# A change to a kernel

A Trainium2 kernel in raw Bass. Each change is traced through the code before it is run; then its result is given, and at the end why.

## The inputs

From the reference program:

~~~python
D_MODEL = 1024
BATCH = 1
SEQ = 256
DEPTH = 2
N_MIXERS = 4
RMS_EPS = 1e-6
HEAD_DIM = 64
N_BUCKETS = 32
MAX_DISTANCE = 1024
N_BIAS_HEADS = D_MODEL // HEAD_DIM
POOL_WINDOWS = (2, 4, 8, 16)
N_POOL_GROUPS = len(POOL_WINDOWS)
POOL_GROUP = D_MODEL // N_POOL_GROUPS
DIL_PAIRS = ((128, 1), (512, 4), (2048, 16))
DIL_HEADS = D_MODEL // HEAD_DIM
DIFF_HEADS = D_MODEL // (2 * HEAD_DIM)
Q_BLOCK = 128
GQA_Q_HEADS = D_MODEL // HEAD_DIM
GQA_KV_HEADS = 4
GQA_WINDOW = 128
D_FF = 7 * D_MODEL // 2
N_EXPERTS = 8
TOP_K = 2
kernel_name = "hybrid_interleaved_encoder"
_drawn_inputs = setup_inputs
def setup_inputs(seed: int = 0) -> dict:
    key = jax.random.key(seed)
    ks = jax.random.split(key, 24)
    f32 = jnp.float32
    def nrm(k, shape, scale):
        return jax.random.normal(k, shape, f32) * scale
    n_a = len(range(0, DEPTH, N_MIXERS))
    n_b = len(range(1, DEPTH, N_MIXERS))
    n_c = len(range(2, DEPTH, N_MIXERS))
    n_d = len(range(3, DEPTH, N_MIXERS))
    n_f = len(range(0, DEPTH, 2))
    n_m = len(range(1, DEPTH, 2))
    D = D_MODEL
    n_dil = len(DIL_PAIRS)
    gqa_cols = (GQA_Q_HEADS + 2 * GQA_KV_HEADS) * HEAD_DIM
    return {
        "x": nrm(ks[0], (BATCH, SEQ, D), 1.0),
        "rel_bias": nrm(ks[1], (N_BUCKETS, N_BIAS_HEADS), 0.5),
        "norm_mix": 1.0 + nrm(ks[2], (DEPTH, D), 0.1),
        "norm_ffn": 1.0 + nrm(ks[3], (DEPTH, D), 0.1),
        "norm_final": 1.0 + nrm(ks[4], (D,), 0.1),
        "a_w_in": nrm(ks[5], (n_a, D, D), D ** -0.5),
        "a_w_group": nrm(ks[6], (n_a, N_POOL_GROUPS, POOL_GROUP, POOL_GROUP), POOL_GROUP ** -0.5),
        "a_scale": 1.0 + nrm(ks[7], (n_a, D), 0.1),
        "a_w_out": nrm(ks[8], (n_a, D, D), D ** -0.5),
        "b_w_in": nrm(ks[9], (n_b, D, n_dil * 3 * DIL_HEADS * HEAD_DIM), D ** -0.5),
        "b_w_out": nrm(ks[10], (n_b, DIL_HEADS * HEAD_DIM, D), (DIL_HEADS * HEAD_DIM) ** -0.5),
        "c_w_in": nrm(ks[11], (n_c, D, 3 * D), D ** -0.5),
        "c_lambda": nrm(ks[12], (n_c, 4, HEAD_DIM), 0.1),
        "c_subln": 1.0 + nrm(ks[13], (n_c, 2 * HEAD_DIM), 0.1),
        "c_w_out": nrm(ks[14], (n_c, D, D), D ** -0.5),
        "d_w_in": nrm(ks[15], (n_d, D, gqa_cols), D ** -0.5),
        "d_sink": nrm(ks[16], (n_d, GQA_Q_HEADS), 1.0),
        "d_w_out": nrm(ks[17], (n_d, GQA_Q_HEADS * HEAD_DIM, D), (GQA_Q_HEADS * HEAD_DIM) ** -0.5),
        "f_w_gate_up": nrm(ks[18], (n_f, D, 2 * D_FF), D ** -0.5),
        "f_w_down": nrm(ks[19], (n_f, D_FF, D), D_FF ** -0.5),
        "m_router": nrm(ks[20], (n_m, D, N_EXPERTS), D ** -0.5),
        "m_w_gate_up": nrm(ks[21], (n_m, N_EXPERTS, D, 2 * D_FF), D ** -0.5),
        "m_w_down": nrm(ks[22], (n_m, N_EXPERTS, D_FF, D), D_FF ** -0.5),
    }
def setup_inputs(seed=0):
    import zlib
    import numpy as np
    out = dict(_drawn_inputs(seed))
    spreads = {}
    factors = {}
    for name, (base, spread) in spreads.items():
        noise = np.random.default_rng([zlib.crc32(name.encode()), seed]).standard_normal(out[name].shape)
        drawn = base * np.exp(spread * noise) if base else spread * noise
        out[name] = __import__('jax').numpy.asarray(drawn.astype(out[name].dtype))
    for name, factor in factors.items():
        out[name] = (out[name] * factor).astype(out[name].dtype)
    return out
~~~

## The kernel

This version passes the check below. Parts that the changes do not touch are left out, as marked.

~~~python
import functools
from contextlib import ExitStack
# ... lines 3 to 10 stand in the diff
S = 256
NT = S // P
KD = D // P
FF = 3584
KF = FF // P
SLABS = FF // 512
HD = 64
HEADS = 16
HH = HEADS // 2
E = 8
CAP = 128
HALF_CAP = 64
LOW = 4
OVER = 4
ITEMS = E + OVER
EPS = 1e-6
SHIFT = 1000.0
BIG = 1.0e30
ALU = mybir.AluOpType
ACT = mybir.ActivationFunctionType
F32 = mybir.dt.float32
F32R = mybir.dt.float32r
I32 = mybir.dt.int32
U32 = mybir.dt.uint32
T_IN = 0
T_GROUP = 4
T_OUT = 5
T_FFN = 9
DOWN = 4 * SLABS
DT = KF // 4
FFN_TILES = DOWN + 2 * DT
T_ATT = T_FFN + FFN_TILES
HALF_TILES = 20
T_MOE = T_ATT + 2 * HALF_TILES
PAIRS0 = SLABS * NT
PAIRS = SLABS // 2
SINGLE = 8 * PAIRS
RANK_OF_SLOT = (-1, 0, LOW, 1, LOW + 1, 2, LOW + 2, 3)
def count(i, per, plus=0):
    if isinstance(i, int):
        return i * per + plus
    register, step, first = i
    return register * (step * per) + (first * per + plus)
def one(i):
    return slice(i, i + 1) if isinstance(i, int) else bass.ds(count(i, 1), 1)
def after(i):
    return i + 1 if isinstance(i, int) else (i[0], i[1], i[2] + 1)
def encoder(nc, x_in, rel_bias, gains_t, norm_ffn, norm_final, a_w_in, a_w_group, a_scale, a_w_out,
            b_w_in, b_w_out, f_w_gate_up, f_w_down, m_router, m_w_gate_up, m_w_down,
            c_ident, c_pool, c_bucket, c_band, c_class, c_tri, c_iota, c_tab, c_dump, out):
    with ExitStack() as ctx:
        sem = lambda name: ctx.enter_context(nc.semaphore(name))
        psum = lambda name: ctx.enter_context(nc.psum_tensor(name, [P, 512], F32))
        arena_bytes = (nc.sbuf_usable_end - nc.sbuf_base - 64) // 64 * 64
        arena = ctx.enter_context(nc.sbuf_tensor("arena", [P, arena_bytes // 4], F32))
        top = [nc.sbuf_base - arena_bytes]
        limit = nc.sbuf_base
        def place(name, shape, dt, parts=P):
            n = 4
            for s in shape:
                n *= s
            t = nc.alloc_sbuf_tensor_at(name, [parts] + list(shape), dt, offset=top[0])
            top[0] += (n + 31) // 32 * 32
            assert top[0] <= limit, (name, top[0] - limit)
            return t
        at_raw = top[0]
        raw = place("raw", [RAW, 2048], F32)
        top[0] = at_raw
        wlo = place("wlo", [RAW, 2048], F32R)
        whi = place("whi", [HI, 2048], F32R)
        x = place("x", [NT, D], F32)
        at_gain = top[0]
        gain = place("gain", [2, D], F32)
        end_gain, top[0] = top[0], at_gain
        biasrev = place("biasrev", [2, 2, 2, S], F32)
        assert top[0] <= end_gain
        top[0] = end_gain
        gainT = place("gainT", [4, KD], F32)
        at_xT = top[0]
        xTh = place("xTh", [KD, S], F32R)
# ... lines 91 to 187 left out
        raw_full = [sem(f"raw_full{i}") for i in range(RAW)]
        over_full = [sem(f"over_full{i}") for i in range(OVER_RAW)]
        hi_done, lo_done, tile_used = sem("hi_done"), sem("lo_done"), sem("tile_used")
# ... lines 191 to 233 left out
        def ffn_tile(gate_up, down, t):
# ... lines 235 to 238 left out
            n, kh = divmod(t - DOWN, DT)
            return down[kh * 512:kh * 512 + 512, n * 512:n * 512 + 512]
        def expert_tile(gate_up, down, t, by_half):
# ... lines 242 to 250 left out
            if by_half:
                h, qn = divmod(t - DOWN, DT)
# ... lines 253 to 255 left out
        def tile_source(t):
            if t < T_GROUP:
                return a_w_in[0][t % 2 * 512:t % 2 * 512 + 512, t // 2 * 512:t // 2 * 512 + 512]
            if t < T_FFN:
                t -= T_OUT
                return a_w_out[0][t % 2 * 512:t % 2 * 512 + 512, t // 2 * 512:t // 2 * 512 + 512]
            if t < T_ATT:
                return ffn_tile(f_w_gate_up[0], f_w_down[0], t - T_FFN)
# ... lines 264 to 274 left out
        def slots(t, item=0):
            if isinstance(item, int):
                t += item * FFN_TILES
                return t % RAW, t % HI
            return (t - T_MOE) % OVER_RAW, (t - T_MOE) % HI
        def full_count(t, item):
            if isinstance(item, int):
                t += item * FFN_TILES
                return raw_full[t % RAW], 16 * ((t - 1) // RAW + 1)
# ... lines 284 to 290 left out
        def make_hi(act, t, item=0):
            r, h = slots(t, item)
            act.wait_ge(*full_count(t, item))
            if t >= HI:
                act.wait_ge(tile_used, used_count(t, item, HI))
# ... lines 296 to 305 left out
        def wblk_backward(t, b, item=0):
            r, h = slots(t, item)
            return backward(whi, h * 2048 + b * 512, HI * 2048), backward(wlo, r * 2048 + b * 512, RAW * 2048)
# ... lines 309 to 320 left out
        def _(sp):
# ... lines 322 to 328 left out
            def load(t):
                if t >= RAW:
                    sp.wait_ge(tile_used, t - RAW + 1)
# ... lines 332 to 338 left out
            def load_expert(t, n, e, by_half=False):
# ... lines 340 to 342 left out
                sp.wait_ge(tile_used, used_count(t_all, n, RAW if isinstance(n, int) else OVER_RAW))
# ... lines 344 to 458 left out
        def _(pe):
# ... lines 460 to 472 left out
            def dense(t0, xh, xl, kbs, banks, after=(), amid=None):
                done = 0
                for n, ks in enumerate(kbs):
# ... lines 476 to 483 left out
                    mm.then_inc(tile_used, 1)
# ... lines 485 to 502 left out
            mm.then_inc(tile_used, 1)
# ... lines 504 to 508 left out
            mm.then_inc(tile_used, 1)
# ... lines 510 to 525 left out
            for g, bank in enumerate((G, U, Y0, Y1)):
# ... lines 527 to 533 left out
                mm.then_inc(*((tile_used, 1) if g == 3 else (grp_psum, 1)))
            pe.wait_ge(grp_lo, 2)
            dense(T_OUT, yTh, yTl, KH, (T, X), [lambda: pe.wait_ge(grp_lo, 4)])
            dense(T_OUT + 2, yTh, yTl, KH, (Y0, Y1), [lambda: turn_x(1, 0)])
# ... lines 538 to 544 left out
            for j in range(SLABS):
                t = T_FFN + 4 * j
# ... lines 547 to 557 left out
            down = [range(4 * qn, 4 * qn + 4) for qn in range(DT)]
            acc = (Y0, Y1), (S0, S1)
            for n in range(2):
                for qn, ks in enumerate(down):
                    t = T_FFN + DOWN + DT * n + qn
# ... lines 563 to 571 left out
                    mm.then_inc(tile_used, 1)
                    if n == 0 and qn == 0:
                        turn_hidden(SLABS - 1, NT, lambda tb: dh[:, tb], NT * SLABS)
                    if n == 1 and qn == DT - 2:
# ... lines 576 to 582 left out
            for half in range(2):
# ... lines 584 to 607 left out
                for s in range(9):
# ... lines 609 to 619 left out
                    for kh in range(2):
# ... lines 621 to 636 left out
                        mm.then_inc(tile_used, 1)
# ... lines 638 to 678 left out
                project(0, 1, [3]).then_inc(tile_used, 1)
# ... lines 680 to 682 left out
                project(1, 0, [3]).then_inc(tile_used, 1)
# ... lines 684 to 740 left out
            def blocks_of(t, by_half):
# ... lines 742 to 746 left out
                if by_half:
                    h, qn = divmod(t - DOWN, DT)
                    return [(h, b, 4 * qn + b, qn == DT - 1 and b == 3) for b in range(4)]
                qn = t - DOWN
                return [(s, 2 * b + s, 2 * qn + b, qn == 2 * DT - 1 and b == 1) for s in range(2) for b in range(2)]
# ... lines 752 to 760 left out
            def full_item(n, k, amid=lambda g: None, late=lambda: None, before_down=lambda: None):
                def product(t, xh, xl, banks):
# ... lines 763 to 766 left out
                    mm.then_inc(tile_used, 1)
# ... lines 768 to 798 left out
                for qn in range(2 * DT):
# ... lines 800 to 805 left out
            def half_item(n, k, amid=lambda g: None, late=lambda: None, by_half=False, before_down=lambda: None):
                def product(t, xs, banks):
# ... lines 808 to 812 left out
                    mm.then_inc(tile_used, 1)
# ... lines 814 to 847 left out
                for t in range(DOWN, FFN_TILES):
                    slab = (t - DOWN) % DT if by_half else (t - DOWN) // 2
                    if not by_half or t < DOWN + DT:
# ... lines 851 to 900 left out
        def _(act):
# ... lines 902 to 942 left out
            for n in range(2):
                ahead(2 * n)
                act.wait_ge(tile_used, 2 * n + 2)
# ... lines 946 to 956 left out
            for g, bank in enumerate((G, U, Y0, Y1)):
                if g < 3:
                    act.wait_ge(grp_psum, g + 1)
                else:
                    act.wait_ge(tile_used, T_GROUP + 1)
# ... lines 962 to 966 left out
            for t in range(T_GROUP, T_OUT + 3):
                ahead(t)
            cut_x(1, 0)
            ahead(T_OUT + 3)
# ... lines 971 to 974 left out
            for j in range(SLABS):
                t = T_FFN + 4 * j
                ahead(t)
                for tb in range(NT):
                    act.wait_ge(tile_used, t + 2)
# ... lines 980 to 990 left out
            for t in range(DOWN, FFN_TILES):
                ahead(T_FFN + t)
# ... lines 993 to 1003 left out
            for half in range(2):
# ... lines 1005 to 1011 left out
                for s in range(9):
# ... lines 1013 to 1016 left out
                    if s % 3 == 2:
                        act.wait_ge(tile_used, t0 + 2 * s + 2)
# ... lines 1019 to 1074 left out
            def y_scaled(n, summed, h):
                act.wait_ge(tile_used, count(n, FFN_TILES, T_MOE + FFN_TILES))
# ... lines 1077 to 1079 left out
            def y_split(n, h, tiles=FFN_TILES):
                act.wait_ge(tile_used, count(n, FFN_TILES, T_MOE + tiles))
# ... lines 1082 to 1085 left out
            def full_item(n, k, y_cut, late=lambda: None, alone=False, amid=lambda g: None):
# ... lines 1087 to 1090 left out
                def silu(j):
                    last_tile = 8 * (j // 2) + 4 if j < 2 * PAIRS else SINGLE + 2
                    act.wait_ge(tile_used, count(n, FFN_TILES, T_MOE + last_tile))
# ... lines 1094 to 1123 left out
            def half_item(n, k, y_cut, late=lambda: None, by_half=False, amid=lambda g: None):
# ... lines 1125 to 1128 left out
                def copy_gate(j):
                    last_tile = 8 * (j // 2) + 4 if j < 2 * PAIRS else SINGLE + 2
                    act.wait_ge(tile_used, count(n, FFN_TILES, T_MOE + last_tile))
# ... lines 1132 to 1134 left out
                def copy_up(j):
                    last_tile = 8 * (j // 2) + 8 if j < 2 * PAIRS else DOWN
                    act.wait_ge(tile_used, count(n, FFN_TILES, T_MOE + last_tile))
# ... lines 1138 to 1205 left out
            def last_split(h):
                if h == 0:
                    act.wait_ge(acc_done, 48 + 48 * LOW - 32)
                y_split(E - 1, h, DOWN + DT * h + DT)
# ... lines 1210 to 1213 left out
                        make_hi(act, T_MOE + t, (m, 1, E))
                    cut_tokens(count((m, 1, 0), 4, 2 * E + 2))
                    def over_amid(g):
                        if g == 0:
                            turned_sel(count((m, 1, 0), 1, 2))
                    def over_split(h):
                        if h == 0:
                            act.wait_ge(sc_psum, count((m, 1, 0), 2, 2))
                        y_split((m, 1, E), h)
                    full_item((m, 1, E), (m, 1, LOW), over_split, alone=True, amid=over_amid)
                with act.Else():
                    act.nop()
            root(4)
            act.wait_ge(rstd_done, 5)
            act.wait_ge(hn_done, 5)
            copy(hn[:, 1], hn[:, 1], out_ready[1], scale=rstd[:, 1:2])
        @block.vector
        def _(dve):
            links, sums = [0], [0]
            def link(ins):
                links[0] += 1
                ins.then_inc(chain, 1)
                dve.wait_ge(chain, links[0])
            def stats(n, between=lambda: None):
                link(nc.vector.tensor_tensor_reduce((hn, squares)[n >= 3][:, 0], x[:, 0], x[:, 0], 1.0, 0.0, ALU.mult, ALU.add,
                                                    accum_out=ss[:, 0:1]))
                dve.wait_ge(sq_done, n + 1)
                nc.vector.tensor_scalar(ms, ss, 1.0 / D, EPS, ALU.mult, ALU.add).then_inc(ms_done, 1)
                between()
                dve.wait_ge(std_done, n + 1)
                nc.vector.reciprocal(rstd, std).then_inc(rstd_done, 1)
                dve.wait_ge(rstd_done, n + 1)
            def lo(dst, src, hi, s):
                return nc.vector.tensor_tensor(dst, src, hi.bitcast(F32), ALU.subtract).then_inc(s, 1)
            def cut_x(n, kh):
                for b, bank in ((0, G), (1, U)) if kh == 0 else ((2, T), (3, X)):
                    dve.wait_ge(tx_hi, 4 * n + b + 1)
                    for kk in range(2):
                        kb = 2 * b + kk
                        last = nc.vector.scalar_tensor_tensor(xTl[:, kb], bank[:, kk * S:kk * S + S], gainT[:, n, kb:kb + 1],
                                                              xTh[:, kb].bitcast(F32), ALU.mult, ALU.subtract)
                    last.then_inc(tx_lo, 1)
            def ahead(t):
                make_lo(dve, t + CUT)
            def add_x(n, banks):
                for tb in range(NT):
                    sl = x[:, tb, n * 512:n * 512 + 512]
                    last = nc.vector.tensor_tensor(sl, banks[tb][:], sl, ALU.add)
                last.then_inc(x_sum, 1)
                sums[0] += 1
                dve.wait_ge(x_sum, sums[0])
            nc.vector.memset(yTh[:, 0:2].bitcast(F32), 0.0).then_inc(spare_zero, 1)
            cut_x(0, 0)
            for b in range(4):
                dve.wait_ge(*((first_hi, b + 1) if b < 3 else (hi_done, 1)))
                sl = slice(b * 512, b * 512 + 512)
                nc.vector.tensor_tensor(wlo[:, 0, sl], raw[:, 0, sl], whi[:, 0, sl].bitcast(F32),
                                        ALU.subtract).then_inc(*((first_lo, 1) if b < 3 else (lo_done, 1)))
            make_lo(dve, 1)
            cut_x(0, 1)
            make_lo(dve, 2)
            dve.wait_ge(x_in_done[0], 64)
            dve.wait_ge(x_in_done[1], 64)
            stats(0)
            for n in range(2):
                ahead(2 * n)
                dve.wait_ge(tile_used, 2 * n + 2)
                nc.vector.tensor_scalar(u[:, 1, n * 512:n * 512 + 512], ((U, Y1)[n])[:], rstd[:, 1:2], None,
                                        ALU.mult).then_inc(u_dve, 1)
                ahead(2 * n + 1)
            for b, bank in enumerate((T, X, S0, S1)):
                dve.wait_ge(mix_hi, b + 1)
                f = lambda t: t[:, 2 * b:2 * b + 2, :].rearrange("p k s -> p (k s)")
                lo(f(mixTl), bank[:], f(mixTh), mix_lo)
            for g, bank in enumerate((G, U, Y0, Y1)):
                dve.wait_ge(grp_hi, g + 1)
                for db in range(2):
                    last = nc.vector.scalar_tensor_tensor(
                        yTl[:, 2 * g + db], bank[:, db * S:db * S + S], scaleT[:, 2 * g + db:2 * g + db + 1],
                        yTh[:, 2 * g + db].bitcast(F32), ALU.mult, ALU.subtract)
                last.then_inc(grp_lo, 1)
            for t in range(T_GROUP, T_OUT + 2):
                ahead(t)
            add_x(0, (T, X))
            ahead(T_OUT + 2)
            cut_x(1, 0)
            dve.wait_ge(tile_used, T_FFN)
            add_x(1, (Y0, Y1))
            cut_x(1, 1)
            ahead(T_OUT + 3)
            stats(1)
            for j in range(SLABS):
                t = T_FFN + 4 * j
                ahead(t)
                ahead(t + 1)
                if j >= 1:
                    for tb in range(NT):
                        dve.wait_ge(ht_hi, NT * (j - 1) + tb + 1)
                        lo(dTl[:, 4 * j - 4:4 * j, tb], (T, X)[tb][:].rearrange("p (c t) -> p c t", c=4),
                           dTh[:, 4 * j - 4:4 * j, tb], ht_lo)
                ahead(t + 2)
                dve.wait_ge(tile_used, t + 4)
                for tb in range(NT):
                    dve.wait_ge(silu_done, NT * j + tb + 1)
                    if j >= 1:
                        dve.wait_ge(ht_psum, NT * j)
                    nc.vector.scalar_tensor_tensor(dh[:, tb], (U, S1)[tb][:], rstd[:, tb:tb + 1], dsilu[:, tb],
                                                   ALU.mult, ALU.mult).then_inc(h_ready, 1)
                ahead(t + 3)
            for t in range(DOWN, FFN_TILES):
                if t < FFN_TILES - 1:
                    ahead(T_FFN + t)
                if t == DOWN:
                    for tb in range(NT):
                        dve.wait_ge(ht_hi, NT * (SLABS - 1) + tb + 1)
                        lo(dTl[:, KF - 4:KF, tb], (T, X)[tb][:].rearrange("p (c t) -> p c t", c=4),
                           dTh[:, KF - 4:KF, tb], ht_lo)
                if t == DOWN + DT - 1:
                    add_x(0, (Y0, Y1))
                if t == FFN_TILES - 2:
                    cut_x(2, 0)
            dve.wait_ge(tile_used, T_ATT)
            add_x(1, (S0, S1))
            cut_x(2, 1)
            stats(2)
            for tb in range(NT):
                last = nc.vector.tensor_scalar(rdiag[:, tb], ident[:], rstd[:, tb:tb + 1], None, ALU.mult)
            last.then_inc(rdiag_done, 1)
            ahead(T_ATT - 1)
            dve.wait_ge(rt_hi, 1)
            lo(routl[:], router[:], routh[:], rt_lo)
            for half in range(2):
                t0 = T_ATT + half * HALF_TILES
                for s in range(9):
                    g, kind = divmod(s, 3)
                    if half == 0 and s == 0:
                        dve.wait_ge(rcols_psum, 1)
                        nc.vector.tensor_copy(rcols[:], S1[:, 0:S]).then_inc(rcols_done, 1)
                        dve.wait_ge(rcols_done, 1)
                    ahead(t0 + 2 * s)
                    if kind < 2:
                        dve.wait_ge(tile_used, t0 + 2 * s + 2)
                        for cb in range(4):
                            last = nc.vector.scalar_tensor_tensor((q, k)[kind][:, g, cb], sets[s % 2][cb][:, 0:S],
                                                                  (-0.125, 1.0)[kind], rcols[:], ALU.mult, ALU.mult)
                        last.then_inc(pj_dve, 1)
                    if s < 8:
                        ahead(t0 + 2 * s + 1)
                def logits(h):
                    head = half * HH + h
                    dve.wait_ge(qk_done, head // 2 + 1)
                    dve.wait_ge(bias_ready, head + 1)
                    if h >= 2:
                        dve.wait_ge(pT_psum, 2 * head - 2)
                    for qt in range(2):
                        last = nc.vector.tensor_tensor_reduce(
                            logit[:, h % 2, qt], score_banks(h // 2, h % 2)[qt][:], bias[:, h % 4, qt], 1.0, 3.0e38,
                            ALU.add, ALU.min, accum_out=nmin[:, h % 2, qt:qt + 1])
                    last.then_inc(logit_done, 1)
                def norm_probs(h):
                    dve.wait_ge(exp_done, half * HH + h + 1)
                    link(nc.vector.reciprocal(rinv[:, h % 2], rsum[:, h % 2]))
                    for qt in range(2):
                        last = nc.vector.tensor_scalar(logit[:, h % 2, qt], logit[:, h % 2, qt],
                                                       rinv[:, h % 2, qt:qt + 1], None, ALU.mult)
                    last.then_inc(prob_done, 1)
                def cut_o(p):
                    dve.wait_ge(o_hi, half * 4 + p + 1)
                    lo(oTl[:, p], S0[:, 0:S], oTh[:, p], o_lo)
                logits(0)
                logits(1)
                for p in range(HH // 2):
                    norm_probs(2 * p)
                    if p >= 1:
                        cut_o(p - 1)
                    norm_probs(2 * p + 1)
                    if p + 1 < HH // 2:
                        logits(2 * p + 2)
                        logits(2 * p + 3)
                ahead(t0 + 17)
                cut_o(HH // 2 - 1)
                dve.wait_ge(tile_used, t0 + 19)
                add_x(0, (G, U))
                if half == 0:
                    ahead(t0 + 18)
                dve.wait_ge(tile_used, t0 + 20)
                add_x(1, (Y0, Y1))
                if half == 0:
                    ahead(t0 + 19)
            cut_x(3, 0)
            cut_x(3, 1)
            def logits_to_sbuf():
                dve.wait_ge(lt_psum, 1)
                nc.vector.tensor_copy(logitsT, Y0[0:E, 0:S]).then_inc(lt_sb, 1)
            stats(3, logits_to_sbuf)
            gap, ex, gates, chosen, picked, gatev = (tiny[:, i, :] for i in (0, 1, 2, 4, 5, 6))
            logs, best, idxf = tiny[:, 7, :], tiny[:, 8, :], tiny[:, 9, 0:4]
            places, over_place, full, kth, mask = (tiny[:, i, :] for i in (10, 11, 12, 13, 14))
            eid, totals = tiny[:, 3, :], tiny[:, 15, :]
            two = lambda t: t.rearrange("p (t e) -> p t e", e=E)
            dve.wait_ge(logits_psum, 1)
# ... lines 1415 to 1574 left out
            def full_item(n, k, amid=lambda t: None, late=lambda: None, y_cut=lambda h: None, alone=False):
# ... lines 1576 to 1584 left out
                def mul(j):
                    last_tile = 8 * (j // 2) + 8 if j < 2 * PAIRS else DOWN
                    dve.wait_ge(tile_used, count(n, FFN_TILES, T_MOE + last_tile))
# ... lines 1588 to 1761 left out
~~~

## The check

Each version is built for the chip and then run in the instruction-level simulator with its race detector on. The run must end, and the outputs must be finite and agree with the reference within bounds. A version can fail by a data race, a semaphore race, a deadlock, NaN or inf, wrong values, a read of memory that it has not written, or a refusal by the build. The simulator fills memory that was never written with NaN and refuses most reads of bytes that still belong to an earlier tile.

## Change 1, to the kernel above

~~~diff
--- before.py
+++ after.py
@@ -3,8 +3,8 @@
 import concourse.bass as bass
 from concourse import mybir
 P = 128
-RAW = 10
-HI = 3
+RAW = 9
+HI = 4
 CUT = 3
 OVER_RAW = 7
 D = 1024
~~~

### Trace

1. The diff has one hunk with two constants. `RAW` goes 10 to 9: slots of `raw`/`wlo`, the `raw_full` list, `t % RAW`, and the load guard `tile_used >= t - RAW + 1`. `HI` goes 3 to 4: slots of `whi`, `t % HI`, and the guard `used_count(t, item, HI)` in `make_hi`. `CUT` stays 3 and `OVER_RAW` stays 7.

2. Space. One slot is 2048 × 4 = 8192 bytes per partition. `wlo` lies over `raw`, so the pair costs 9 × 8192, and `whi` costs 4 × 8192. 9 + 4 = 13 and 10 + 3 = 13, so every later offset is unchanged and `assert top[0] <= limit` sees the same sum. No refusal comes from here.

3. Full counts. `full_count` gives 16·((t−1)//RAW+1). For RAW 9: t=1 gives 16, t=8 gives 16, t=9 (slot 0) gives 16, t=10 (slot 1) gives 32, t=18 (slot 0) gives 32. Slot 0 starts at tile 9 because tile 0's formula gives 0. The same pattern held for 10, so the counts remain consistent.

4. Raw reuse in the static part. Tile 9 goes to slot 0, and `load(9)` waits for `tile_used >= 1`, which is tile 0 used. That is the right occupant. Whether other transfers placed between loads on `sp` now create a cycle rests on lines left out.

5. `whi` reuse. Tile 4 goes to slot 0 once tile 0 is used; tile 9 goes to slot 1 after tile 5, at `tile_used >= 6`. The slot itself is safe. Under HI 3, however, tile 9 waited for `tile_used >= 7`. Does any consumer depend on that stronger value?

6. The PE runs `dense(T_OUT, yTh, yTl, KH, (T, X), ...)`. T_OUT = 5. `tile_source` gives tile 5 rows 0:512 and columns 0:512 of `a_w_out`, and tile 6 rows 512:1024 of the same columns. Both accumulate into banks T and X, and T and X are complete only at `tile_used` 7.

7. The Vector engine reads these banks after `for t in range(T_GROUP, T_OUT + 2): ahead(t)`, that is t = 4, 5, 6, followed at once by `add_x(0, (T, X))`. `add_x` has no wait before its reads, and its `x_sum` wait follows them. The last call is `ahead(6)` = `make_lo(dve, 9)`, which needs the high part of tile 9 from the Scalar engine.

8. Before the change, the high part of tile 9 was made after `tile_used >= 9 - 3 + 1 = 7`, so tile 6 had finished and T and X were final. After it, the guard is 9 − 4 + 1 = 6, so only tile 5 is finished. The raw load of tile 9 needs only `tile_used >= 1`, which adds nothing.

9. Could another wait close it? The Vector engine's last printed waits before the loop are `grp_hi` 1 to 4; they precede its own `grp_lo` increments. The PE waits for `grp_lo` 4 before its second slab, so tile 6 runs after those increments. Nothing there orders tile 6 before `add_x`. By contrast `add_x(1, (Y0, Y1))` has its own `dve.wait_ge(tile_used, T_FFN)`. The body of `make_lo` is left out, but none of its inputs (raw data, high part) requires tile 6 to be used.

10. The consequence is that PE writes to T and X for tile 6 stand beside Vector reads of the same banks with no order. The Trainium skill's PSUM page states that two engines in one bank and quadrant at once raise a collision, and that the chip does not arbitrate. A partial sum could also be added.

11. The same pattern appears in the FFN. At t = DOWN+DT−1 = 34, `ahead(43)` makes tile 46, whose guard was 44 (all seven tiles 37 to 43 of n = 0) and is now 43. `add_x(0, (Y0, Y1))` then reads while tile 43 may still be accumulating. This is a second instance.

12. Over items. Static tiles end at 91 + 336 = 427. With RAW 10, 427 % 10 = 7, so over slot 0 last held tile 420 = 427 − 7. With RAW 9, slot 0 last held tile 423, while a distance of `OVER_RAW` guards only 420. This would be a further overwrite, only if an over item runs and subject to the unseen `used_count`.

13. Ranking: steps 8 to 10 come first in the program, on an unconditional path. Step 11 comes later and step 12 is conditional. The forecast is a data race on PSUM banks T and X between the second output slab's matmuls and `add_x(0, (T, X))`.

Verdict before the run: it fails with a data race (chance of passing: 4 in 100).

### Result

The version failed with a data race.

~~~text
PsumBankConflict: PSUM bank conflict (core 0): DVE READ(bT) and the earlier PE WRITE(bT) both use PSUM bank 2, partitions 0-31, and nothing orders them: the earlier instruction is PE instruction #235 and engine DVE is only synchronized with PE instructions through #223.
Prior Instruction I-3126 :  PE Matmult out=[dt.float32@bT_set+511:[[512, 128], [-1, 512]]] in=[dt.float32r@wlo_50_set+14335:[[18432, 128], [-1, 512]], dt.float32r@yTh_82_set+1792:[[2048, 128], [1, 128]]] start_tensor_calc=False stop_tensor_calc=True tile_size=(128, 128) tile_position=(0, 0) 
Current Instruction I-14235 : DVE TensorTensor out=[dt.float32@x_52_set:[[2048, 128], [1, 512]]] in=[dt.float32@bT_set:[[512, 128], [1, 512]], dt.float32@x_52_set:[[2048, 128], [1, 512]]] op=AluOpType.add 
~~~

## Trying a fix

Steps 6 to 8 found this fault: DVE's read of `bT` is `add_x(0, (T, X))`, and PE instruction #235, past the synchronized #223, is the `wlo` matmul ending a slab in T. Step 11's twin and step 12's slot shift need their own waits; later readers already have them.

~~~diff
--- before.py
+++ after.py
@@ -341,5 +341,5 @@
                 if t >= FFN_TILES:
                     t -= FFN_TILES
-                sp.wait_ge(tile_used, used_count(t_all, n, RAW if isinstance(n, int) else OVER_RAW))
+                sp.wait_ge(tile_used, used_count(t_all, n, RAW if isinstance(n, int) else OVER_RAW - 3 * (t < 4)))
                 gu, dn = m_w_gate_up[0, one(e)], m_w_down[0, one(e)]
                 src = expert_tile(gu.rearrange("o k n -> (o k) n"), dn.rearrange("o k n -> (o k) n"), t, by_half)
@@ -1295,4 +1295,5 @@
             for t in range(T_GROUP, T_OUT + 2):
                 ahead(t)
+            dve.wait_ge(tile_used, T_OUT + 2)
             add_x(0, (T, X))
             ahead(T_OUT + 2)
@@ -1330,4 +1331,5 @@
                            dTh[:, KF - 4:KF, tb], ht_lo)
                 if t == DOWN + DT - 1:
+                    dve.wait_ge(tile_used, T_FFN + DOWN + DT)
                     add_x(0, (Y0, Y1))
                 if t == FFN_TILES - 2:
~~~

The waits for 7 and 44 restore the counts that the `HI` guard of 3 supplied, so they add no cycle. Over tiles 0 to 3 wait for static tiles 423 to 426, the occupants of raw slots 0 to 3; the largest of these counts, 427, was already demanded by over tile 6. The main risk is a left-out reader that also leaned on the tighter guard, or a left-out `sp` order that fails with nine raw slots. Space is unchanged. Chance of passing: 72 in 100.

The patched version passed the check.

The run bears out that the wait for 7 removes the reported race with `HI = 4` kept. The wait for 44 orders step 11's pair in the same way, but no run reported that pair. The version was not run on a chip. No hunk was tested alone. The third guesses at left-out `used_count` and slot lines; "need their own waits" is unproven for step 12. From the second over item on, the ring of 7 realigns (42 = 6·7).

## Why change 1 failed

The rule that decides the case is that accesses by two engines to one PSUM bank and quadrant must be ordered; it stands in both the message and the Trainium skill's PSUM page. Before the change, these reads borrowed their order from the `whi` reuse guard, through `make_lo`. On a chip the collision error arises where the two accesses meet in time, and a read that comes too early misses the last products even without one.

The trace in hindsight. The forecast was right. Step 8 decided it with the guard falling from 7 to 6, and step 9 looked for another wait. Steps 5, 8 and 11 rest on `used_count`, whose body is left out, and step 9 on `make_lo` and on `dense` calling its `after` entries. The message confirms the missing order for bank T. Step 11's numbers recount correctly (tile 46, guard 44 to 43), but its pair was never reported by a run. The pass of the patched version clears step 4's doubt about a load cycle for the path that ran. Step 12's over-slot doubt stays open for the version before the patch: left-out lines may close it, and if they do not, it still needs an over item to run. The pass, with the third hunk in place, settles neither.

To carry over. When the depth of a buffer ring grows, check each access that has no wait of its own and was ordered only through the ring's reuse guard. Recompute that guard against the last instruction that the access must follow, which for an accumulator read is the last matmul into the bank.
